# A change to a kernel

A Trainium2 kernel in raw Bass for eight cores. Each change is traced through the code before it is run; then its result is given, and at the end why.

## The inputs

From the reference program:

~~~python
D_MODEL = 1024
BATCH = 1
SEQ = 1024
DEPTH = 1
CONV_CH = D_MODEL
CONV_WIDTH = 31
HEAD_DIM = 128
HEADS_PER_GROUP = 4
ATTN_GROUPS = ((128, 1), (512, 4), (2048, 16))
N_GROUPS = len(ATTN_GROUPS)
N_ATTN_HEADS = HEADS_PER_GROUP * N_GROUPS
ATTN_WIDTH = N_ATTN_HEADS * HEAD_DIM
ATTN_OUT_WIDTH = HEADS_PER_GROUP * HEAD_DIM
BLOCK = 128
D_FF = 2816
EPS = 1e-6
IN_WIDTH = 2 * CONV_CH + 3 * ATTN_WIDTH + 2 * D_MODEL
kernel_name = "hybrid_conformer_dilated_attn_block"
_drawn_inputs = setup_inputs
def setup_inputs(seed: int = 0) -> dict:
    key = jax.random.key(seed)
    ks = jax.random.split(key, 24)
    def w(k, shape, fan_in):
        return jax.random.normal(k, shape, jnp.float32) * (fan_in ** -0.5)
    def gain(k, shape):
        return 1.0 + 0.02 * jax.random.normal(k, shape, jnp.float32)
    def small(k, shape):
        return 0.02 * jax.random.normal(k, shape, jnp.float32)
    Lr = DEPTH
    return {
        "x": jax.random.normal(ks[0], (BATCH, SEQ, D_MODEL), jnp.float32),
        "ffn1_norm": gain(ks[1], (Lr, D_MODEL)),
        "ffn1_w_gate": w(ks[2], (Lr, D_MODEL, D_FF), D_MODEL),
        "ffn1_w_up": w(ks[3], (Lr, D_MODEL, D_FF), D_MODEL),
        "ffn1_w_down": w(ks[4], (Lr, D_FF, D_MODEL), D_FF),
        "mix_norm": gain(ks[5], (Lr, D_MODEL)),
        "w_in": w(ks[6], (Lr, D_MODEL, IN_WIDTH), D_MODEL),
        "conv_dw_kernel": w(ks[7], (Lr, CONV_WIDTH, CONV_CH), CONV_WIDTH),
        "conv_dw_bias": small(ks[8], (Lr, CONV_CH)),
        "conv_ln_gain": gain(ks[9], (Lr, CONV_CH)),
        "conv_ln_bias": small(ks[10], (Lr, CONV_CH)),
        "conv_w_out": w(ks[11], (Lr, CONV_CH, D_MODEL), CONV_CH),
        "attn_w_out": w(ks[12], (Lr, ATTN_OUT_WIDTH, D_MODEL), ATTN_OUT_WIDTH),
        "w_o": w(ks[13], (Lr, D_MODEL, D_MODEL), D_MODEL),
        "ffn2_norm": gain(ks[14], (Lr, D_MODEL)),
        "ffn2_w_gate": w(ks[15], (Lr, D_MODEL, D_FF), D_MODEL),
        "ffn2_w_up": w(ks[16], (Lr, D_MODEL, D_FF), D_MODEL),
        "ffn2_w_down": w(ks[17], (Lr, D_FF, D_MODEL), D_FF),
        "final_norm": gain(ks[18], (D_MODEL,)),
    }
def setup_inputs(seed=0):
    import zlib
    import numpy as np
    out = dict(_drawn_inputs(seed))
    spreads = {}
    factors = {'ffn1_norm': 6.014,
     'mix_norm': 6.257,
     'conv_dw_bias': 34.26,
     'conv_ln_gain': 172.755,
     'conv_ln_bias': 177.68,
     'ffn2_norm': 28.902,
     'final_norm': 24.284}
    for name, (base, spread) in spreads.items():
        noise = np.random.default_rng([zlib.crc32(name.encode()), seed]).standard_normal(out[name].shape)
        drawn = base * np.exp(spread * noise) if base else spread * noise
        out[name] = __import__('jax').numpy.asarray(drawn.astype(out[name].dtype))
    for name, factor in factors.items():
        out[name] = (out[name] * factor).astype(out[name].dtype)
    return out
~~~

## The kernel

This version passes the check below. Parts that the changes do not touch are left out, as marked.

~~~python
from contextlib import ExitStack
import numpy as np
import concourse.bass as bass
from concourse import mybir
F32 = mybir.dt.float32
F32R = mybir.dt.float32r
ALU = mybir.AluOpType
ACT = mybir.ActivationFunctionType
AXX = mybir.AxisListType.X
CORES = 8
P = 128
SEQ = 1024
D_MODEL = 1024
KT = D_MODEL // P
# ... lines 15 to 18 left out
SLOTS = 4
GROUPS = 3
DILATION = (1, 4, 16)
SCALE = float(P) ** -0.5
EPS = 1e-6
MASKED = 1e30
WINDOW = 2 * P
OWN = 3 * P
TOKENS = 704
PART = TOKENS // 2
NEAR = 320
NEAR_EACH = 192
CONV_FROM = 48
# ... lines 32 to 43 stand in the diff
GRANULE = 512
RING = 10
STAGE = 7
# ... lines 47 to 49 left out
for _c, _n in enumerate(CHUNKS):
    for _i in range(_n):
        G_TILE.append(_g)
        D_TILE.append(len(LOADS))
        _w = STAGE if _c else 4
        LOADS.append((_g, _w))
# ... lines 56 to 109 left out
SLAB = 1024
# ... lines 111 to 137 left out
BANK_USES, B_TILE, B_UP, B_DOWN = [], [], [], []
# ... lines 139 to 162 left out
Q_UNIT, Q_T_UNIT, K_UNIT = (0, 1, 3), (2, 4, 5), 6
LAST_PIECES = ((0, 384), (384, 768), (768, 1024))
FROM_ACT = 384
LAST_FEATURES = 4 * (len(FF2) - 1)
def build_block(nc, first_in, x_in, w_slabs, taps_in, consts, slopes_in, dists, final_gain, out):
    with ExitStack() as ctx:
        def alloc(name, shape, dt=F32, scope=ctx):
            return scope.enter_context(nc.sbuf_tensor(name, shape, dt))
# ... lines 171 to 175 left out
        taps = alloc("taps", [P, KT * TAPS])
        const = alloc("const", [P, N_CONST])
        ident = const[:, C_IDENT:C_IDENT + P]
# ... lines 179 to 187 stand in the diff
        neg_max = alloc("neg_max", [P, SLOTS])
        denom = alloc("denom", [P, SLOTS])
        row_sq = alloc("row_sq", [P, 2, 3])
        row_rstd = alloc("row_rstd", [P, 2])
        with ExitStack() as model:
            h_hi = alloc("h_hi", [P, KT, TOKENS], F32R, model)
            h_lo = alloc("h_lo", [P, KT, TOKENS], F32R, model)
            t_hi = alloc("t_hi", [P, 3, 4, PART], F32R, model)
            t_lo = alloc("t_lo", [P, 3, 4, PART], F32R, model)
        with ExitStack() as opening:
            alloc("h_first", [P, 2 * KT * TOKENS], F32, opening)
# ... lines 199 to 218 stand in the diff
            alloc("attention_place", [P, 2 * KT * TOKENS - 6 * SLAB], F32, second)
            f2_hi = alloc("f2_hi", [P, FT, P], F32R, second)
            f2_lo = alloc("f2_lo", [P, FT, P], F32R, second)
            alloc("x_own_place", [P, sum(BLOCKS) * SLOTS * P + D_MODEL - 2 * FT * P], F32, second)
            later_raw = alloc("later_raw", [P, 2 * SLAB], F32, second)
        alloc("h_place", [P, 2 * KT * TOKENS + 24 * PART])
        with ExitStack() as ffn1:
            x_and_norms = alloc("x_and_norms", [P, N_VEC + KT * TOKENS], F32, ffn1)
            vec = x_and_norms[:, 0:N_VEC]
            x_t = x_and_norms[:, N_VEC:].rearrange("p (k t) -> p k t", k=KT)
            first_load = x_and_norms[:, 0:N_VEC + TOKENS]
            f_hi = alloc("f_hi", [P, max(CHUNKS), TOKENS], F32R, ffn1)
# ... lines 231 to 233 left out
            acc = alloc("acc", [P, TOKENS], F32, ffn1)
            half_sum = acc[:, :].rearrange("p (h t) -> p h t", h=2)
        with ExitStack() as mixer:
            alloc("norms_place", [P, N_VEC], F32, mixer)
            with ExitStack() as convolution:
                z = alloc("z", [P, KT, 2, CONV_EACH], F32, convolution)
            with ExitStack() as squares:
                y_square = alloc("y_square", [P, KT, P], F32, squares)
            alloc("z_place", [P, KT, 2, CONV_EACH], F32, mixer)
            with ExitStack() as gating:
                u_gate = alloc("u_gate", [P, 2, 2 * CONV_EACH], F32, gating)
                u_val = alloc("u_val", [P, 2, 2 * CONV_EACH], F32, gating)
# ... lines 246 to 251 stand in the diff
            q_t = [alloc(f"q_t{g}", [P, SLOTS, P], F32, mixer) for g in range(GROUPS)]
            own_hi = alloc("own_hi", [P, KT, P], F32R, mixer)
            own_lo = alloc("own_lo", [P, KT, P], F32R, mixer)
        with ExitStack() as last:
            alloc("norms_kept", [P, N_VEC], F32, last)
            mix_a = alloc("mix_a", [P, D_MODEL], F32, last)
            x2 = mix_a
            mix = alloc("mix", [P, D_MODEL], F32, last)
# ... lines 260 to 266 stand in the diff
            h2_lo = alloc("h2_lo", [P, KT, P], F32R, last)
        ps = ctx.enter_context(nc.psum_tensor("ps", [P, 8, 512], F32))
        def pair(b):
# ... lines 270 to 272 left out
        def bank(n):
            return ps[:, (n + BANK_FROM) % 8, :]
        def parts(ap):
            return ap.rearrange("p (h t) -> p h t", h=2)
        def conv_columns(ap):
            return ap[:, NEAR:TOKENS].rearrange("p (s j) -> p s j", s=2)[:, :, CONV_FROM:NEAR_EACH]
# ... lines 279 to 282 left out
        SET_A, SET_B = (7, 0, 1), (2, 3, 4)
        SCORE_BANKS = (SET_A, SET_A, SET_B, SET_A)
        WEIGHT_BANKS = (SET_A, SET_B, SET_A, SET_B)
# ... lines 286 to 305 left out
        slab_rounded, slab_split, slab_used = sem("slab_rounded"), sem("slab_split"), sem("slab_used")
# ... lines 307 to 320 left out
        v_ready, v_made, k_ready, k_made = sem("v_ready"), sem("v_made"), sem("k_ready"), sem("k_made")
        own_made = sem("own_made")
        q_ready, q_made, q_turned, q_t_made = sem("q_ready"), sem("q_made"), sem("q_turned"), sem("q_t_made")
# ... lines 324 to 328 left out
        scores_ready, biased, max_made, max_negated = (
            sem("scores_ready"), sem("biased"), sem("max_made"), sem("max_negated"))
        exp_made, denom_inverted, p_ready = sem("exp_made"), sem("denom_inverted"), sem("p_ready")
        p_turned, p_t_made = sem("p_turned"), sem("p_t_made")
        o_ready, a_rounded, a_ready = sem("o_ready"), sem("a_rounded"), sem("a_ready")
# ... lines 334 to 344 left out
        down2_ready, most_added, x3_made, gained, out_stored = (
            sem("down2_ready"), sem("most_added"), sem("x3_made"), sem("gained"), sem("out_stored"))
# ... lines 347 to 352 stand in the diff
                return flat(raw[:, 4 * n:4 * n + 4, :])
            if n < N_RAW + 2:
# ... lines 355 to 362 left out
        def raw_slab(s):
            return raw_slot(s // 2)[:, s % 2 * SLAB:(s % 2 + 1) * SLAB]
# ... lines 365 to 393 left out
        def _(sp):
# ... lines 395 to 400 left out
            for d in range(1, N_LOADS):
# ... lines 402 to 406 left out
                if d >= 2:
                    sp.wait_ge(granule_split, sum(LOADS[d - 2]))
# ... lines 409 to 419 left out
            for d in range(N_DMAS):
                if d < N_RAW:
                    sp.wait_ge(granule_split, sum(LOADS[min(N_LOADS - 2 + d, N_LOADS - 1)]))
                else:
                    if d == EXTRA_FROM[0]:
                        sp.wait_ge(v_ready, sum(BLOCKS))
                    if d == EXTRA_FROM[1]:
                        sp.wait_ge(scores_ready, SLOTS * GROUPS)
                    if d == EXTRA_FROM[2]:
                        sp.wait_ge(o_ready, SLOTS)
# ... lines 430 to 441 left out
            sp.dma_start(out[:, FROM_ACT:D_MODEL], mix[:, FROM_ACT:D_MODEL]).then_inc(out_stored, 16)
            sp.wait_ge(out_stored, 32)
        @block.gpsimd
        def _(pool):
# ... lines 446 to 460 left out
            for i in range(KT):
                pool.wait_ge(u_gated, i + 1)
                pool.wait_ge(u_scaled, 2 * i + 2)
                p.tensor_tensor(z[:, i].rearrange("p s j -> p (s j)"), u_val[:, i % 2], u_gate[:, i % 2],
                                ALU.mult).then_inc(z_made, 1)
            pool.wait_ge(o_ready, SLOTS)
            pool.wait_ge(gates_ready, 4)
            pool.dma_start(gain_row[:, :], final_gain.to_broadcast([P, D_MODEL])).then_inc(gain_loaded, 16)
        @block.tensor
        def _(pe):
# ... lines 471 to 476 left out
            def cols(k, width=P):
                return slice(k * width, (k + 1) * width)
            def opened(s, first, before=1):
                first.then_inc(slab_used if s else granule_used, before)
            def wait_bank(b):
                if b >= 8:
                    what, n = BANK_USES[b - 8]
# ... lines 484 to 486 left out
            def both_parts(b, g, k, moving, start, stop):
                hi, lo = w_hi[:, g % RING, cols(k)], w_lo[:, g % RING, cols(k)]
                m_hi, m_lo = moving
                dst = [pair(b)[:, h] for h in range(2)]
# ... lines 491 to 537 left out
            def product(dst, g, n, start, stop):
# ... lines 539 to 541 left out
                for k in range(4):
                    hi, lo = w_hi[:, g % RING, cols(k)], w_lo[:, g % RING, cols(k)]
# ... lines 544 to 593 left out
            def value_slab(g, j, banks):
                s = S_V[g][j]
                pe.wait_ge(slab_split, s + 1)
                for kk in range(2):
                    k = 2 * j + kk
# ... lines 599 to 605 stand in the diff
                            opened(s, first)
                        if k == KT - 1:
                            end.then_inc(v_ready, 1)
# ... lines 609 to 612 left out
            statistics(1, lambda h: bank(4 + h)[:, 0:PART]).then_inc(mean_ready, 1)
            for d in range(KT):
                end = pe.transpose(bank(6 + d // 4)[:, cols(d % 4)], x_t[:, d, OWN:OWN + P], ident)
            end.then_inc(x_turned, 1)
            value_slab(2, 2, (0, 1, 2, 3))
            for i in range(KT):
                for w in range(2):
# ... lines 620 to 628 left out
                    for k in range(KT):
                        first, end = products(two(bank(b)[:, 0:2 * CONV_EACH]), weights(s, cols(k)),
                                              (conv_columns(h_hi[:, k]), conv_columns(h_lo[:, k])), k == 0, k == KT - 1)
                        if k == 0:
                            opened(s, first)
# ... lines 634 to 640 stand in the diff
                elif n < 8:
                    pe.wait_ge(v_made, n - 4 + 1)
                else:
                    wait_read(*UNITS[n - 8])
            def queries(g):
                wait_unit(Q_UNIT[g])
                for j in range(4):
                    s = S_Q[g] + j
                    pe.wait_ge(slab_split, s + 1)
                    for kk in range(2):
                        k = 2 * j + kk
                        first, end = products(bank(4 + Q_UNIT[g]), (own_hi[:, k], own_lo[:, k]),
# ... lines 653 to 656 left out
            def turn_queries(g):
                pe.wait_ge(q_made, g + 1)
                wait_unit(Q_T_UNIT[g])
# ... lines 660 to 678 left out
            for g in (2, 1, 0):
                for m in range(SLOTS):
# ... lines 681 to 683 left out
            def channel_mean(done):
                src = y if done is y_mean_ready else y_square
                for i in range(KT):
                    end = pe.matmul(bank(LN_BANK)[:, 0:P], mean_ones, src[:, i, :], start=(i == 0), stop=(i == KT - 1))
                end.then_inc(done, 1)
# ... lines 689 to 706 stand in the diff
                if m == 3:
                    pe.wait_ge(y_rooted, 1)
                if m >= 2:
                    pe.wait_ge(a_ready, m - 1)
                for n in range(KEYS // P):
                    end = pe.transpose(bank(WEIGHT_BANKS[m][n // 4])[:, cols(n % 4)], s_buf[m % 2][:, cols(n)], ident)
                    if n % 4 == 3 or n == KEYS // P - 1:
# ... lines 714 to 727 stand in the diff
                    first, end = products(bank(banks[h]), left, weights(s, cols(h, 512)), start, stop)
                    if h == 0:
                        opened(s, first)
                    if stop:
                        end.then_inc(done, 1)
            def gate_slabs(w, first, end):
                if first == 0:
                    if w:
                        pe.wait_ge(gates_kept, 2)
                    else:
                        pe.wait_ge(v_made, sum(BLOCKS))
                for k in range(first, end):
                    rows_slab(S_GATES + w * KT + k, (own_hi[:, k], own_lo[:, k]), GATE_BANKS, k == 0, k == KT - 1, gates_ready)
            pe.wait_ge(k_made, SLOTS * GROUPS - 2)
# ... lines 742 to 747 left out
            pe.wait_ge(v_made, BLOCKS[2] + 1)
# ... lines 749 to 753 left out
            attend(0)
            turn_weights(1)
            gate_slabs(0, 4, 6)
# ... lines 757 to 763 stand in the diff
            gate_slabs(1, 0, 2)
            pe.wait_ge(y_squared, 1)
            channel_mean(y_var_ready)
            attend(2)
            gate_slabs(1, 2, 3)
            turn_weights(3)
# ... lines 770 to 776 stand in the diff
            def turn_mixed(j):
                pe.wait_ge(mixed, j + 1)
                if j >= 2:
                    pe.wait_ge(m_ready, j - 1)
                for i in range(2):
                    end = pe.transpose(quarter(TURN_BANK[j])[:, cols(i)], mix[:, cols(2 * j + i)], ident)
# ... lines 783 to 885 left out
        def _(act):
# ... lines 887 to 889 left out
            a.activation(row_rstd[:, 0:1], eps[:, :], ACT.Copy).then_inc(table_loaded, 1)
# ... lines 891 to 897 left out
            def split_to(g):
                while ops_done[0] < len(F_OPS) and F_OPS[ops_done[0]][2] < g:
# ... lines 900 to 910 left out
                    a.activation(ringed(w_hi, first, n, wide), staged(d, at, n, wide), ACT.Copy).then_inc(granule_rounded, n)
                    ops_done[0] += 1
            def split_until(n):
                split_to(G_END)
                for s in range(done[0], min(n, N_SLABS)):
# ... lines 916 to 921 left out
                    a.activation(ring_slab(w_hi, s), raw_slab(s), ACT.Copy).then_inc(slab_rounded, 1)
# ... lines 923 to 947 left out
            a.activation(parts(rstd[:, :]), pair(B_TILE[0] + 4), ACT.Sqrt, bias=eps[:, :]).then_inc(rooted, 1)
            def round_form(n):
                a.activation(form_hi(n), form_temp(n), ACT.Copy).then_inc(form_rounded, 1)
            def round_hidden1(i):
                act.wait_ge(hid_made, i + 1)
                a.activation(f_hi[:, i - FIRST_TILE[chunk_of(i)]], hid, ACT.Copy).then_inc(f_rounded, 1)
# ... lines 954 to 980 left out
            for c, n in enumerate(CHUNKS):
                for i in range(max(PLAIN, FIRST_TILE[c]), FIRST_TILE[c] + n):
# ... lines 983 to 990 left out
                    a.activation(gbuf[:, first_part], part_bank(B_TILE[i] + 1), ACT.Copy).then_inc(p1_kept, 1)
# ... lines 992 to 1011 left out
            for h in range(2):
                a.activation(x_own[:, h * 512:(h + 1) * 512], bank(6 + h), ACT.Copy).then_inc(x_own_made, 1)
# ... lines 1014 to 1025 left out
            act.wait_ge(token_made, len(TOKEN_BLOCKS))
            keep_values(2, 0)
            def keep_queries(g):
# ... lines 1029 to 1032 left out
                else:
                    act.wait_ge(z_made, KT)
                a.activation(q_tok[:, g % 2], bank(4 + Q_UNIT[g]), ACT.Copy,
# ... lines 1036 to 1043 stand in the diff
            keep_queries(2)
            keep_turned_queries(1)
            at_slab(S_K[2])
            keep_turned_queries(2)
            for g in (2, 1, 0):
                for m in range(SLOTS):
# ... lines 1050 to 1054 left out
            def normalise(m):
                act.wait_ge(denom_inverted, m + 1)
# ... lines 1057 to 1070 stand in the diff
            normalise(0)
            at_slab(S_V[1][3])
            keep_values(1, 4)
# ... lines 1074 to 1099 left out
            a.activation(ln_rstd[:, :], bank(LN_BANK)[:, 0:P], ACT.Sqrt, bias=eps[:, :]).then_inc(y_rooted, 1)
# ... lines 1101 to 1110 left out
            a.activation(n_hi[:, :, :], y[:, :, :], ACT.Copy).then_inc(n_rounded, 1)
# ... lines 1112 to 1114 left out
            for j in range(4):
                at_slab(S_CONV + 2 * j + 3)
                act.wait_ge(m_turned, j + 1)
                a.activation(m_hi[:, 2 * j:2 * j + 2, :], quarter(TURN_BANK[j]).rearrange("p (i t) -> p i t", i=2),
                             ACT.Copy).then_inc(m_rounded, 1)
            def row_squares(n, i, lo, hi):
                if n or i:
                    act.wait_ge(row_squared, 2 * n + i)
                a.activation(sq_row[:, 0:hi - lo], x2[:, lo:hi], ACT.Square, accum_out=row_sq[:, n, i:i + 1]).then_inc(
# ... lines 1124 to 1146 left out
            def round_hidden(n):
                tiles = FF2[n] // P
                act.wait_ge(f2_turned, n + 1)
                a.activation(f2_hi[:, 4 * n:4 * n + tiles, :],
                             bank(TURN_BANK[n % 2])[:, 0:FF2[n]].rearrange("p (i t) -> p i t", i=tiles),
                             ACT.Copy).then_inc(f2_rounded, 1)
# ... lines 1153 to 1171 left out
            a.activation(mix[:, 0:FROM_ACT], mix[:, 0:FROM_ACT], ACT.Copy, scale=row_rstd[:, 1:2]).then_inc(final_made[0], 1)
# ... lines 1173 to 1175 left out
        def _(dve):
# ... lines 1177 to 1180 left out
            def split_to(g):
                while ops_done[0] < len(F_OPS) and F_OPS[ops_done[0]][2] < g:
                    d, at, first, n, wide = F_OPS[ops_done[0]]
                    dve.wait_ge(granule_rounded, first + n)
                    v.tensor_tensor(ringed(w_lo, first, n, wide), staged(d, at, n, wide),
                                    ringed(w_hi, first, n, wide).bitcast(F32), ALU.subtract).then_inc(granule_split, n)
                    ops_done[0] += 1
            def split_until(n):
                split_to(G_END)
                for s in range(done[0], min(n, N_SLABS)):
                    dve.wait_ge(slab_rounded, s + 1)
                    v.tensor_tensor(ring_slab(w_lo, s), raw_slab(s), ring_slab(w_hi, s).bitcast(F32),
                                    ALU.subtract).then_inc(slab_split, 1)
# ... lines 1194 to 1196 left out
            def prep(n, d, gain):
                g = vec[:, gain + d:gain + d + 1]
                if n:
                    v.tensor_scalar(h_hi[:, d], x_t[:, d], g, None, ALU.mult).then_inc(prep_rounded, 1)
                dve.wait_ge(prep_rounded, KT * n + d + 1)
                v.scalar_tensor_tensor(h_lo[:, d], x_t[:, d], g, h_hi[:, d].bitcast(F32), ALU.mult,
                                       ALU.subtract).then_inc(prep_ready, 1)
# ... lines 1204 to 1228 left out
            v.reciprocal(rstd[:, :], rstd[:, :]).then_inc(rstd_ready, 1)
            dve.wait_ge(rstd_ready, 1)
            def normalise(dst, k0, n, part):
                for k in range(n):
                    v.scalar_tensor_tensor(dst[:, k], x_t[:, k0 + k, part], vec[:, V_NORM1 + k0 + k:V_NORM1 + k0 + k + 1],
                                           rstd[:, part], ALU.mult, ALU.mult).then_inc(normed, 1)
            def rest_of_form(n):
                dve.wait_ge(form_rounded, n + 1)
                v.tensor_tensor(form_lo(n), form_temp(n), form_hi(n).bitcast(F32), ALU.subtract).then_inc(form_ready, 1)
            def second_half_forms(k0):
# ... lines 1239 to 1243 left out
                v.tensor_tensor(spare(1)[:, k], spare(1)[:, k], half_sum, ALU.subtract).then_inc(t3_made, 1)
                v.tensor_tensor(spare(0)[:, k], half_sum, spare(0)[:, k], ALU.add).then_inc(t2_made, 1)
            for i in range(PLAIN):
                split_to(G_TILE[i] + RING)
                dve.wait_ge(gate_ready, i + 1)
                v.tensor_tensor(parts(gbuf), pair(B_TILE[i]), parts(rstd[:, :]), ALU.mult).then_inc(gate_scaled, 1)
# ... lines 1250 to 1252 left out
                v.tensor_tensor(gbuf, gbuf, rstd[:, :], ALU.mult).then_inc(gate_weighted, 1)
                if i == 1:
                    dve.wait_ge(normed, 8)
                    v.tensor_tensor(spare(0), spare(0), spare(1), ALU.subtract).then_inc(t1_made, 1)
# ... lines 1257 to 1262 left out
                v.tensor_tensor(parts(hid), pair(B_UP[i]), parts(gbuf), ALU.mult).then_inc(hid_made, 1)
# ... lines 1264 to 1273 left out
                v.tensor_tensor(f_lo[:, i], hid, f_hi[:, i].bitcast(F32), ALU.subtract).then_inc(f_ready, 1)
            dve.wait_ge(normed, 16)
            v.tensor_tensor(spare(0), spare(1), spare(0), ALU.subtract).then_inc(t4_made, 1)
# ... lines 1277 to 1299 left out
            def make_hidden(i):
# ... lines 1301 to 1304 left out
                v.tensor_tensor(hid, hid, gbuf, ALU.mult).then_inc(hid_made, 1)
            def rest_of_hidden1(i, f):
                dve.wait_ge(f_rounded, i + 1)
                v.tensor_tensor(f_lo[:, f], hid, f_hi[:, f].bitcast(F32), ALU.subtract).then_inc(f_ready, 1)
            for c, n in enumerate(CHUNKS):
                for i in range(max(PLAIN, FIRST_TILE[c]), FIRST_TILE[c] + n):
# ... lines 1311 to 1319 left out
                    v.tensor_tensor(half_sum[:, 0], part_bank(b), gbuf[:, first_part], ALU.subtract).then_inc(u2_made, 1)
# ... lines 1321 to 1329 left out
                    v.tensor_tensor(hid[:, second_part], half_sum[:, 1], part_bank(b + 3), ALU.subtract).then_inc(c22_made, 1)
                    v.tensor_tensor(gbuf[:, second_part], part_bank(b + 3), half_sum[:, 0],
                                    ALU.subtract).then_inc(t5_made, 1)
# ... lines 1333 to 1342 left out
                last = FIRST_TILE[c] + n - 1
# ... lines 1344 to 1380 left out
            v.reciprocal(rstd[:, :], rstd[:, :]).then_inc(rstd_ready, 1)
# ... lines 1382 to 1389 left out
            def conv_steps(count):
                for n in range(conv_done[0], min(conv_done[0] + count, CONV_STEPS)):
# ... lines 1392 to 1405 left out
                    else:
                        v.scalar_tensor_tensor(y[:, i, :], src, k, y[:, i, :], ALU.mult, ALU.add).then_inc(conv_step, 1)
# ... lines 1408 to 1410 left out
            for i in range(KT):
                at_slab(S_U + 2 * i)
                for w, dst in enumerate((u_gate, u_val)):
# ... lines 1414 to 1418 left out
                    v.tensor_tensor(two(dst[:, i % 2]), two(bank(U_BANK[i % 2][w])[:, 0:2 * CONV_EACH]),
                                    conv_columns(rstd[:, :]), ALU.mult).then_inc(u_scaled, 1)
# ... lines 1421 to 1424 left out
            dve.wait_ge(token_made, len(TOKEN_BLOCKS))
            v.tensor_scalar(half_rstd[:, :], tok_rstd[:, OWN_BLOCK:OWN_BLOCK + 1], 0.5, None, ALU.mult).then_inc(half_made, 1)
            at_slab(S_V[2][3])
            conv_steps(10)
            def keep_keys(g, m):
                (lo, hi), n = SPAN[g], (2 - g) * SLOTS + m
                dve.wait_ge(k_ready, n + 1)
                v.tensor_tensor(k_t[g][:, m, :], bank(4 + K_UNIT + n)[:, 0:hi - lo], rstd[:, lo:hi],
                                ALU.mult).then_inc(k_made, 1)
            at_slab(S_Q[2] + 3)
            for g in (2, 1, 0):
                for m in range(SLOTS):
                    at_slab(S_K[g] + m)
                    keep_keys(g, m)
                    conv_steps(4 * BLOCKS[g] - 4)
# ... lines 1440 to 1443 left out
            def soften(m):
                for g in range(GROUPS):
                    at = slice(KEY_AT[g], KEY_AT[g + 1])
# ... lines 1447 to 1453 stand in the diff
                dve.wait_ge(max_made, m + 1)
                v.tensor_scalar(neg_max[:, m:m + 1], denom[:, m:m + 1], -SCALE, None, ALU.mult).then_inc(max_negated, 1)
            def invert_sum(m):
                dve.wait_ge(exp_made, m + 1)
# ... lines 1458 to 1465 stand in the diff
            conv_steps(9)
            at_slab(S_V[1][1])
# ... lines 1468 to 1490 left out
            v.tensor_tensor(y[:, :, :], y[:, :, :], over_tiles(bank(LN_BANK)[:, 0:P]), ALU.subtract).then_inc(y_centred, 1)
            dve.wait_ge(y_centred, 1)
            v.tensor_tensor(y_square[:, :, :], y[:, :, :], y[:, :, :], ALU.mult).then_inc(y_squared, 1)
# ... lines 1494 to 1499 left out
            v.tensor_tensor(y[:, :, :], y[:, :, :], over_tiles(ln_rstd[:, :]), ALU.mult).then_inc(y_scaled, 1)
            dve.wait_ge(y_scaled, 1)
            for i in range(KT):
                v.tensor_scalar(y[:, i, :], y[:, i, :], vec[:, V_LNG + i:V_LNG + i + 1], vec[:, V_LNB + i:V_LNB + i + 1],
                                ALU.mult, ALU.add).then_inc(y_biased, 1)
# ... lines 1505 to 1509 left out
            v.tensor_tensor(n_lo[:, :, :], y[:, :, :], n_hi[:, :, :].bitcast(F32), ALU.subtract).then_inc(n_ready, 1)
            at_slab(S_ATTN + 3)
            for h in range(2):
# ... lines 1513 to 1515 left out
                v.scalar_tensor_tensor(mix_a[:, at], gates[:, 1, at], 1.0, bank(YA_BANKS[h]), ALU.add,
                                       ALU.mult).then_inc(ya_gated, 1)
            def rest_of_mixed(j):
                dve.wait_ge(m_rounded, j + 1)
                v.tensor_tensor(m_lo[:, 2 * j:2 * j + 2, :], quarter(TURN_BANK[j]).rearrange("p (i t) -> p i t", i=2),
                                m_hi[:, 2 * j:2 * j + 2, :].bitcast(F32), ALU.subtract).then_inc(m_ready, 1)
            for j in range(4):
# ... lines 1523 to 1526 left out
                v.scalar_tensor_tensor(mix[:, at], gates[:, 0, at], 1.0, quarter(YC_BANK[j]), ALU.add,
                                       ALU.mult).then_inc(yc_gated, 1)
# ... lines 1529 to 1535 left out
            def rest_of_h2(j):
                dve.wait_ge(h2_rounded, 2 * j + 2)
                for k in (2 * j, 2 * j + 1):
                    v.scalar_tensor_tensor(h2_lo[:, k, :], quarter(TURN_BANK[j])[:, k % 2 * P:k % 2 * P + P],
                                           vec[:, V_NORM2 + k:V_NORM2 + k + 1], h2_hi[:, k, :].bitcast(F32),
                                           ALU.mult, ALU.subtract).then_inc(h2_ready, 1)
# ... lines 1542 to 1567 left out
            def weigh_hidden(n):
# ... lines 1569 to 1572 left out
                v.scalar_tensor_tensor(f2[:, n % 2, 0:FF2[n]], bank(HIDDEN_BANKS[n % 2][1])[:, 0:FF2[n]], row_rstd[:, 0:1],
                                       g2[:, n % 2, 0:FF2[n]], ALU.mult, ALU.mult).then_inc(f2_made, 1)
            def rest_of_hidden(n):
                tiles = FF2[n] // P
                dve.wait_ge(f2_rounded, n + 1)
                v.tensor_tensor(f2_lo[:, 4 * n:4 * n + tiles, :],
                                bank(TURN_BANK[n % 2])[:, 0:FF2[n]].rearrange("p (i t) -> p i t", i=tiles),
                                f2_hi[:, 4 * n:4 * n + tiles, :].bitcast(F32), ALU.subtract).then_inc(f2_ready, 1)
# ... lines 1581 to 1596 left out
            def close_piece(i):
                lo, hi = LAST_PIECES[i]
# ... lines 1599 to 1602 left out
            def gain_piece(i):
                lo, hi = LAST_PIECES[i]
                dve.wait_ge(x3_made, i + 1)
                v.tensor_tensor(mix[:, lo:hi], x2[:, lo:hi], gain_row[:, lo:hi], ALU.mult).then_inc(gained, 1)
# ... lines 1607 to 1619 left out
            v.tensor_scalar(mix[:, FROM_ACT:D_MODEL], mix[:, FROM_ACT:D_MODEL], row_rstd[:, 1:2], None,
                            ALU.mult).then_inc(final_made[1], 1)
def _shape_constants():
    consts = np.zeros((P, N_CONST), np.float32)
    consts[:, C_IDENT:C_IDENT + P] = np.eye(P)
    consts[:, C_MEAN:C_MEAN + P] = 1.0 / D_MODEL
    slope_cols = np.zeros((P, N_SLOPES), np.float32)
    heads = np.arange(1, SLOTS * GROUPS + 1, dtype=np.float32)
    slopes = np.power(np.float32(2.0), -8.0 * heads / np.float32(SLOTS * GROUPS))
    for m in range(SLOTS):
        for g in range(GROUPS):
            slope_cols[:, m * GROUPS + g] = -slopes[g * SLOTS + m] * DILATION[g] / SCALE
    return consts, slope_cols
def _column_tokens(core):
    end = WINDOW * (core // 2 + 1) + core % 2
    own = end - 2 * np.arange(4 * P, 0, -1)
# ... lines 1636 to 1650 stand in the diff
    gate, up, down = (t[n][0] for n in ("ffn1_w_gate", "ffn1_w_up", "ffn1_w_down"))
    for c, n in enumerate(CHUNKS):
        first = FIRST_TILE[c]
        for i in range(first, first + n):
            g, u = _columns(gate, i * P), _columns(up, i * P)
            half = SLAB // 2
            if i == 0:
                yield np.stack([g.reshape(P, 4, 2 * P), u.reshape(P, 4, 2 * P)], axis=2).reshape(P, 2 * SLAB)
                continue
            yield np.concatenate([g, u] if i < PLAIN else [g[:, :half], u[:, half:], g[:, half:], u[:, :half]], axis=1)
        rows = down[first * P:(first + n) * P].reshape(n, P, KT, P)
# ... lines 1662 to 1666 left out
def _slabs(t):
# ... lines 1668 to 1671 left out
    def pairs_of_rows(first):
        rows = w_in[:, first:first + 512].reshape(4, 2, P, 512)
# ... lines 1674 to 1678 left out
    def values(g):
# ... lines 1680 to 1697 left out
    rows = t["conv_w_out"][0].reshape(2, 4, P, 4, 256)
# ... lines 1699 to 1701 left out
    rows = t["w_o"][0].reshape(2, 4, P, 4, 256)
    for j, half in WO_ORDER:
        yield rows[half, :, :, j].transpose(1, 0, 2).reshape(P, SLAB)
    gate, up, down = (t[n][0] for n in ("ffn2_w_gate", "ffn2_w_up", "ffn2_w_down"))
# ... lines 1706 to 1738 left out
    for core in range(CORES):
# ... lines 1740 to 1752 left out
    for core in range(CORES):
# ... lines 1754 to 1756 left out
~~~

## The check

Each version is built for the chip and then run in the instruction-level simulator with its race detector on. The run must end, and the outputs must be finite and agree with the reference within bounds. A version can fail by a data race, a semaphore race, a deadlock, NaN or inf, wrong values, a read of memory that it has not written, or a refusal by the build. The simulator fills memory that was never written with NaN and refuses most reads of bytes that still belong to an earlier tile.

## Change 1, to the kernel above

~~~diff
--- before.py
+++ after.py
@@ -32,12 +32,20 @@
 CONV_EACH = NEAR_EACH - CONV_FROM
 SPAN = ((NEAR, TOKENS), (P, 4 * P), (0, 4 * P))
 BLOCKS = tuple((hi - lo) // P for lo, hi in SPAN)
-KEYS = sum(hi - lo for lo, hi in SPAN)
-KEY_AT = (0, 384, 768, KEYS)
-TOKEN_BLOCKS = tuple(slice(_t, _t + P) for _t in (0, P, 2 * P, 3 * P, NEAR, NEAR + P, NEAR + 2 * P))
-TOKEN_FROM = (0, 0, 0, 1, 2, 3, 4, 5, 7)
-FIRST_BLOCK = (4, 1, 0)
-OWN_BLOCK = 3
+SCORED = (3 * P, 2 * P, P)
+KEYS = sum(SCORED)
+KEY_AT = (0, 3 * P, 5 * P, KEYS)
+CLASSES = 4
+IN_CLASS = P // CLASSES
+CLASS_ORDER = (0, 2, 1, 3)
+OLDER = slice(P, OWN)
+VALUE_COLUMNS = (tuple(slice(NEAR + b * P, NEAR + (b + 1) * P) for b in range(3)),
+                 (slice(P, OWN, 2), slice(P + 1, OWN, 2), slice(OWN, OWN + P)),
+                 tuple(slice(c, 4 * P, CLASSES) for c in CLASS_ORDER))
+TOKEN_BLOCKS = VALUE_COLUMNS[2] + VALUE_COLUMNS[1] + VALUE_COLUMNS[0]
+FIRST_BLOCK = (7, 4, 0)
+OWN_BLOCK = 6
+TOKEN_FROM = (0, 0, 0, 2, 3, 4, 5, 7, 10)
 CHUNKS = (4, 4, 3, 3, 4, 4)
 PLAIN = CHUNKS[0]
 FIRST_TILE = tuple(sum(CHUNKS[:c]) for c in range(len(CHUNKS)))
@@ -179,9 +187,10 @@
         mean_ones = const[:, C_MEAN:C_MEAN + P]
         slopes = alloc("slopes", [P, N_SLOPES])
         eps = alloc("eps", [P, 1])
-        scores_odd = alloc("scores_odd", [P, KEYS])
-        rstd = scores_odd[:, 0:TOKENS]
-        gain_row = scores_odd[:, 0:D_MODEL]
+        scores_and_gain = alloc("scores_and_gain", [P, D_MODEL])
+        scores_odd = scores_and_gain[:, 0:KEYS]
+        rstd = scores_and_gain[:, 0:TOKENS]
+        gain_row = scores_and_gain[:, 0:D_MODEL]
         f2 = raw[:, 2 * STAGE - 2:2 * STAGE, :]
         tok_rstd = alloc("tok_rstd", [P, len(TOKEN_BLOCKS)])
         half_rstd = alloc("half_rstd", [P, 1])
@@ -199,20 +208,21 @@
             squares1 = alloc("squares1", [P, KT, TOKENS], F32, opening)
         with ExitStack() as attention:
             p_t = alloc("p_t", [P, KEYS], F32, attention)
+            alloc("p_place", [P, 4 * P], F32, attention)
             gates = alloc("gates", [P, 2, D_MODEL], F32, attention)
             a_hi = alloc("a_hi", [P, SLOTS, P], F32R, attention)
             a_lo = alloc("a_lo", [P, SLOTS, P], F32R, attention)
             n_hi = alloc("n_hi", [P, KT, P], F32R, attention)
             n_lo = alloc("n_lo", [P, KT, P], F32R, attention)
             late_raw = alloc("late_raw", [P, 2, 2 * SLAB], F32, attention)
-            alloc("attention_rest", [P, 2 * KT * TOKENS - KEYS - 2 * D_MODEL - 2 * SLOTS * P - 2 * KT * P - 4 * SLAB], F32,
+            alloc("attention_rest", [P, 2 * KT * TOKENS - KEYS - 4 * P - 2 * D_MODEL - 2 * SLOTS * P - 2 * KT * P - 4 * SLAB], F32,
                   attention)
             v_tok = [alloc(f"v_tok{g}", [P, BLOCKS[g], SLOTS * P], F32, attention) for g in range(GROUPS)]
             x_own = alloc("x_own", [P, D_MODEL], F32, attention)
             dist = alloc("dist", [P, KEYS], F32, attention)
             y = alloc("y", [P, KT, P], F32, attention)
         with ExitStack() as values:
-            alloc("values_place", [P, KEYS + 2 * D_MODEL + 2 * SLOTS * P + 2 * KT * P + 4 * SLAB + 768], F32, values)
+            alloc("values_place", [P, 2 * KT * TOKENS], F32, values)
             value_raw = alloc("value_raw", [P, 2, 2 * SLAB], F32, values)
         with ExitStack() as second:
             last_raw = alloc("last_raw", [P, 3, 2 * SLAB], F32, second)
@@ -246,6 +256,7 @@
             with ExitStack() as queries:
                 q_tok = alloc("q_tok", [P, 2, SLOTS * P], F32, queries)
             scores_even = alloc("scores_even", [P, KEYS], F32, mixer)
+            y_pairs = alloc("y_pairs", [P, 4, P], F32, mixer)
             s_buf = (scores_even, scores_odd)
             ln_rstd = alloc("ln_rstd", [P, P], F32, mixer)
             k_t = [alloc(f"k_t{g}", [P, SLOTS, BLOCKS[g] * P], F32, mixer) for g in range(GROUPS)]
@@ -260,7 +271,7 @@
             g2 = mix[:, :].rearrange("p (a b) -> p a b", a=2)
             m_hi = alloc("m_hi", [P, KT, P], F32R, last)
             sq_row = alloc("sq_row", [P, 512], F32, last)
-            alloc("ln_place", [P, KT * 2 * CONV_EACH + KEYS + P - 3 * D_MODEL - 512], F32, last)
+            alloc("ln_place", [P, KT * 2 * CONV_EACH + KEYS + 5 * P - 3 * D_MODEL - 512], F32, last)
             key_raw = alloc("key_raw", [P, 3, 2 * SLAB], F32, last)
             m_lo = alloc("m_lo", [P, KT, P], F32R, last)
             h2_hi = alloc("h2_hi", [P, KT, P], F32R, last)
@@ -347,6 +358,10 @@
         final_made = [sem(f"final_made{h}") for h in range(2)]
         def flat(ap):
             return ap.rearrange("p a b -> p (a b)")
+        def in_order(ap):
+            return ap.rearrange("p (t b c) -> p c b t", b=2, c=2)
+        def in_classes(ap):
+            return ap.rearrange("p (c b t) -> p c b t", b=2, c=2)
         def raw_slot(d):
             n = SLOT[d]
             if n < N_RAW:
@@ -599,7 +614,7 @@
                     if g == 2:
                         pe.wait_ge(prep_ready, KT + k + 1)
                     for b in range(BLOCKS[g]):
-                        t = slice(SPAN[g][0] + b * P, SPAN[g][0] + (b + 1) * P)
+                        t = VALUE_COLUMNS[g][b]
                         first, end = products(bank(banks[b]), (h_hi[:, k, t], h_lo[:, k, t]),
                                               weights(s, cols(kk, 512)), k == 0, k == KT - 1)
                         if kk == 0 and b == 0:
@@ -634,7 +649,7 @@
                     end.then_inc(u_ready, 1)
             value_slab(2, 3, (0, 1, 2, 3))
             def wait_read(what, count):
-                pe.wait_ge({"q": q_made, "q_t": q_t_made, "k": k_made}[what], count)
+                pe.wait_ge({"q": q_made, "q_t": q_t_made, "k": k_made}[what], 2 * count if what == "q_t" else count)
             def wait_unit(n):
                 if n < 4:
                     pe.wait_ge(u_scaled, 2 * (KT - 2) + n + 1)
@@ -689,18 +704,25 @@
             def scores(m):
                 if m == 0:
                     pe.wait_ge(k_made, SLOTS * GROUPS)
-                    pe.wait_ge(q_t_made, GROUPS)
+                    pe.wait_ge(q_t_made, 2 * GROUPS)
                 elif m == 1:
                     pe.wait_ge(biased, GROUPS)
                 elif m == 2:
                     pe.wait_ge(v_made, sum(BLOCKS))
                 else:
-                    pe.wait_ge(p_t_made, 3)
+                    pe.wait_ge(p_t_made, 2)
                     pe.wait_ge(a_ready, 1)
-                for g in range(GROUPS):
-                    end = pe.matmul(bank(SCORE_BANKS[m][g])[:, 0:BLOCKS[g] * P], q_t[g][:, m, :], k_t[g][:, m, :],
-                                    start=True, stop=True)
-                    end.then_inc(scores_ready, 1)
+                near, middle, far = (bank(b) for b in SCORE_BANKS[m])
+                pe.matmul(near[:, 0:3 * P], q_t[0][:, m, :], k_t[0][:, m, :], start=True, stop=True).then_inc(scores_ready, 1)
+                for c in range(2):
+                    rows = cols(c, 2 * IN_CLASS)
+                    pe.matmul(middle[rows, 0:P], q_t[1][:, m, rows], k_t[1][:, m, c:2 * P:2], start=True, stop=True)
+                pe.matmul(middle[:, P:2 * P], q_t[1][:, m, :], k_t[1][:, m, 2 * P:3 * P], start=True, stop=True).then_inc(
+                    scores_ready, 1)
+                for n, c in enumerate(CLASS_ORDER):
+                    rows = cols(n, IN_CLASS)
+                    end = pe.matmul(far[rows, 0:P], q_t[2][:, m, rows], k_t[2][:, m, c:4 * P:CLASSES], start=True, stop=True)
+                end.then_inc(scores_ready, 1)
             def turn_weights(m):
                 pe.wait_ge(p_ready, m + 1)
                 pe.wait_ge(biased, GROUPS * (2, 3, 4, 4)[m])
@@ -714,14 +736,17 @@
                         end.then_inc(p_turned, 1)
             def attend(m):
                 pe.wait_ge(v_made, sum(BLOCKS))
-                pe.wait_ge(p_t_made, 3 * (m + 1))
-                n = 0
-                for g in range(GROUPS):
-                    for b in range(BLOCKS[g]):
-                        end = pe.matmul(bank(WEIGHT_BANKS[m][0])[:, 0:P], v_tok[g][:, b, cols(m)], p_t[:, cols(n)],
-                                        start=(n == 0), stop=(n == KEYS // P - 1))
-                        n += 1
-                end.then_inc(o_ready, 1)
+                pe.wait_ge(p_t_made, 2 * (m + 1))
+                dst = bank(WEIGHT_BANKS[m][0])
+                for b in range(3):
+                    pe.matmul(dst[:, 0:P], v_tok[0][:, b, cols(m)], p_t[:, cols(b)], start=(b == 0), stop=False)
+                for c in range(2):
+                    rows = cols(c, 2 * IN_CLASS)
+                    pe.matmul(dst[:, rows], v_tok[1][:, c, cols(m)], p_t[:, cols(3)][:, rows], start=False, stop=False)
+                for n in range(CLASSES):
+                    rows = cols(n, IN_CLASS)
+                    pe.matmul(dst[:, rows], v_tok[2][:, n, cols(m)], p_t[:, cols(5)][:, rows], start=False, stop=False)
+                pe.matmul(dst[:, 0:P], v_tok[1][:, 2, cols(m)], p_t[:, cols(4)], start=False, stop=True).then_inc(o_ready, 1)
             def rows_slab(s, left, banks, start, stop, done):
                 pe.wait_ge(slab_split, s + 1)
                 for h in range(2):
@@ -757,7 +782,7 @@
             scores(3)
             gate_slabs(0, 6, 8)
             pe.wait_ge(conv_step, CONV_STEPS)
-            pe.wait_ge(p_t_made, 6)
+            pe.wait_ge(p_t_made, 4)
             channel_mean(y_mean_ready)
             attend(1)
             turn_weights(2)
@@ -770,7 +795,7 @@
             gate_slabs(1, 3, 5)
             attend(3)
             gate_slabs(1, 5, 8)
-            pe.wait_ge(p_t_made, 9)
+            pe.wait_ge(p_t_made, 6)
             for k in range(SLOTS):
                 pe.wait_ge(a_ready, k + 1)
                 rows_slab(S_ATTN + k, (a_hi[:, k], a_lo[:, k]), YA_BANKS, k == 0, k == SLOTS - 1, ya_ready)
@@ -1036,8 +1061,10 @@
                              scale=tok_rstd[:, OWN_BLOCK:OWN_BLOCK + 1]).then_inc(q_made, 1)
             def keep_turned_queries(g):
                 act.wait_ge(q_turned, g + 1)
-                a.activation(q_t[g][:, :, :], bank(4 + Q_T_UNIT[g]).rearrange("p (m t) -> p m t", m=SLOTS),
-                             ACT.Copy).then_inc(q_t_made, 1)
+                turned = bank(4 + Q_T_UNIT[g]).rearrange("p (m t b c) -> p m t b c", m=SLOTS, b=2, c=2)
+                sorted_q = q_t[g][:, :, :].rearrange("p m (c b t) -> p m t b c", b=2, c=2)
+                for c in range(2):
+                    a.activation(sorted_q[:, :, :, :, c], turned[:, :, :, :, c], ACT.Copy).then_inc(q_t_made, 1)
             keep_queries(0)
             keep_queries(1)
             keep_turned_queries(0)
@@ -1057,14 +1084,14 @@
                 a.activation(s_buf[m % 2][:, :], s_buf[m % 2][:, :], ACT.Copy,
                              scale=denom[:, m:m + 1]).then_inc(p_ready, 1)
             def keep_turned_weights(m):
-                for n in range(3):
+                for n in range(2):
                     width = min(512, KEYS - 512 * n)
-                    act.wait_ge(p_turned, 3 * m + n + 1)
+                    act.wait_ge(p_turned, 2 * m + n + 1)
                     a.activation(p_t[:, 512 * n:512 * n + width], bank(WEIGHT_BANKS[m][n])[:, 0:width],
                                  ACT.Copy).then_inc(p_t_made, 1)
             def round_output(m):
                 act.wait_ge(o_ready, m + 1)
-                a.activation(a_hi[:, m, :], bank(WEIGHT_BANKS[m][0])[:, 0:P], ACT.Copy).then_inc(a_rounded, 1)
+                a.activation(in_order(a_hi[:, m, :]), in_classes(bank(WEIGHT_BANKS[m][0])[:, 0:P]), ACT.Copy).then_inc(a_rounded, 1)
             at_slab(S_V[1][0])
             exponentials(0)
             at_slab(S_V[1][1])
@@ -1447,7 +1474,7 @@
                     n = m * GROUPS + g
                     dve.wait_ge(scores_ready, n + 1)
                     v.scalar_tensor_tensor(s_buf[m % 2][:, at], dist[:, at], slopes[:, n:n + 1],
-                                           bank(SCORE_BANKS[m][g])[:, 0:BLOCKS[g] * P], ALU.mult,
+                                           bank(SCORE_BANKS[m][g])[:, 0:SCORED[g]], ALU.mult,
                                            ALU.add).then_inc(biased, 1)
                 dve.wait_ge(biased, 3 * (m + 1))
                 v.tensor_reduce(denom[:, m:m + 1], s_buf[m % 2][:, :], AXX, ALU.max).then_inc(max_made, 1)
@@ -1458,8 +1485,8 @@
                 v.reciprocal(denom[:, m:m + 1], denom[:, m:m + 1]).then_inc(denom_inverted, 1)
             def rest_of_output(m):
                 dve.wait_ge(a_rounded, m + 1)
-                v.tensor_tensor(a_lo[:, m, :], bank(WEIGHT_BANKS[m][0])[:, 0:P], a_hi[:, m, :].bitcast(F32),
-                                ALU.subtract).then_inc(a_ready, 1)
+                v.tensor_tensor(in_order(a_lo[:, m, :]), in_classes(bank(WEIGHT_BANKS[m][0])[:, 0:P]),
+                                in_order(a_hi[:, m, :].bitcast(F32)), ALU.subtract).then_inc(a_ready, 1)
             at_slab(S_V[1][0])
             conv_steps(9)
             soften(0)
@@ -1636,15 +1663,18 @@
     return np.concatenate([own, own[NEAR:] - 1])
 def _distances(core):
     tokens = _column_tokens(core)
-    query = tokens[OWN:OWN + P, None]
-    cols = []
-    for g, (lo, hi) in enumerate(SPAN):
-        key = tokens[None, lo:hi]
-        back = query - key
-        steps = back // DILATION[g]
-        valid = (key >= 0) & (back >= 0) & (back % DILATION[g] == 0) & (steps <= P)
-        cols.append(np.where(valid, steps, MASKED))
-    return np.concatenate(cols, axis=1).astype(np.float32)
+    query = tokens[OWN:OWN + P].reshape(IN_CLASS, CLASSES)
+    out = np.empty((P, KEYS), np.float32)
+    for n, c in enumerate(CLASS_ORDER):
+        near, middle, far = VALUE_COLUMNS
+        columns = (near, (middle[c % 2], middle[2]), (far[n],))
+        for g, pieces in enumerate(columns):
+            key = np.concatenate([tokens[piece] for piece in pieces])[None, :]
+            back = query[:, c, None] - key
+            steps = back // DILATION[g]
+            valid = (key >= 0) & (back >= 0) & (back % DILATION[g] == 0) & (steps <= P)
+            out[n * IN_CLASS:(n + 1) * IN_CLASS, KEY_AT[g]:KEY_AT[g + 1]] = np.where(valid, steps, MASKED)
+    return out
 def _columns(w, first):
     return w[:, first:first + P].reshape(KT, P, P).transpose(1, 0, 2).reshape(P, SLAB)
 def _loads(t):
~~~

### Trace

1. Hunks in diff order.
- Constants: `KEYS`, `KEY_AT`, `TOKEN_BLOCKS` (7 to 10), `FIRST_BLOCK`, `OWN_BLOCK`, `TOKEN_FROM`; new `SCORED`, `CLASS_ORDER`, `VALUE_COLUMNS`.
- `scores_and_gain` [P, 1024] holds `scores_odd`, `rstd`, `gain_row`.
- `p_place`, `attention_rest`, `values_place`, `y_pairs`, `ln_place`: layout.
- `in_order`, `in_classes`: views.
- `value_slab`: strided stationary columns.
- `wait_read`: doubled `q_t` count.
- `scores`: matmuls per class; waits on `q_t_made`, `p_t_made`.
- `attend`: products on column subsets; later `p_t_made` waits 4 and 6.
- ACT: `keep_turned_queries` in two halves, `keep_turned_weights` in two pieces, `round_output` reordered.
- DVE: `soften` width, `rest_of_output` reordered.
- Host: `_distances`.

2. Layout. The old `KEYS` is 384 + 384 + 512 = 1280; the new one is 384 + 256 + 128 = 768.
- Attention: `p_t` 768 plus `p_place` 512 gives 1280, so `gates` stays put. `attention_rest` subtracts `KEYS - 4 * P`-style terms totalling the same 1280, so `v_tok` starts at 2·8·704 = 11264 as before.
- `values_place`: the old sum is 1280 + 2048 + 1024 + 2048 + 4096 + 768 = 11264, the new one 11264.
- Mixer: `scores_even` 768 plus `y_pairs` 512 gives 1280. `ln_place`: 1280 + 128 = 768 + 640.
- `y_pairs` is not used in the printed lines. Nothing grows, since `scores_and_gain` falls from 1280 to 1024.

3. What moved? `x_own` ends at 11264 + 5120 + 1024 = 17408. `dist` is 17408 to 18176, and `y` 18176 to 19200 instead of 18688 to 19712. Does another overlay now reach `y` unguarded? `later_raw` starts at 11264 + 6144 = 17408 and ends at 19456. It covered the old `dist` and the first 768 floats of the old `y`, so its loads already had to follow the last use of `y`. `value_raw` ends at 15360 and does not reach. The form buffers `t_lo` end at 19712; they belong to FFN1, and `y` is first written by convolution steps that need `z`, itself made from `u_ready` products behind FFN1 on the in-order PE. The new bytes of `y` are covered by those chains.

4. `rstd` shares bytes with `scores_odd`. `soften(1)` writes it on DVE after `keep_keys`, which reads `rstd`; the overlap existed before in the same bytes. `gain_row` spans 1024 floats, past `scores_odd` at 768. Its DMA waits `o_ready` SLOTS; `attend(3)` follows every transpose of weights, so the scores are dead by then.

5. Query order. Source index is 4t + 2b + c, destination 64c + 32b + t. Positions 0–31 hold residue 0 (c=0,b=0), 32–63 residue 2, 64–95 residue 1, 96–127 residue 3. `CLASS_ORDER = (0, 2, 1, 3)` agrees. The source for one c has free strides m 128, t 4, b 2; the destination m 128, t 1, b 32. That is three free dims, within the 4-D tensor layout. The two halves write all 128 positions per head.

6. Does the middle group take the right keys? Columns step two tokens, so dilation 4 is two columns and a key shares the query's column parity. Rows 0–63 (residues 0, 2) are even, rows 64–127 odd. For c=1, `k_t[1][:, m, 1:256:2]` is 128 columns, absolute 129 to 383. `VALUE_COLUMNS[1][1] = slice(129, 384, 2)` is the same list. The own block is absolute 384 to 511, kept whole with the mask removing the other parity. The reach of 128 steps is 256 columns, from 384 back to 128: covered.

7. The far group: dilation 16 is eight columns, hence the same residue mod 4, and 384 mod 4 is 0. n=1, c=2: `2:512:4` gives 128 columns, and `v_tok[2][:, 1]` comes from `slice(2, 512, 4)`. n=3, c=3 gives 3 to 511, in bounds. `_distances` fills rows 32n with `(middle[c % 2], middle[2])` and `far[n]`, in the order of the score columns 384, 256, 128. Query rows are reshaped (32, 4) with column c, matching step 5.

8. PSUM writes in `scores`. Outputs start at partitions 0/64 and 0/32/64/96, which the Trainium skill's TensorE page permits as column tiles. `middle[rows, 0:P]` twice, then `middle[:, P:2 * P]` with `start=True`: does the last one destroy the first? The PSUM page says `first_mm` clears bits and not data; no later matmul accumulates there, so the 128 earlier columns remain readable. `scores_ready` rises three times per head, on the final matmul of each group, and matmuls complete in order, so earlier tiles have landed. `soften` reads exactly 384, 256, 128 written columns.

9. `attend`: `b == 0` has `start=True` over all 128 partitions and columns 0–127, setting every bit. The subsets `dst[:, rows]` add with `start=False`, and the closing full-width matmul carries `stop=True` and `o_ready`. Chunks: near 0–2, middle older 3, middle own 4, far 5. Columns `rows` of chunk 3 meet `v_tok[1][:, c]`, those of chunk 5 meet `v_tok[2][:, n]`. All six chunks and ten value blocks are used.

10. Counts. Six transposes raise `p_turned` at n=3 and n=5, two per head. ACT waits `2 * m + n + 1` with widths 512 and 256; head 0 waits 1, 2, head 3 waits 7, 8. `attend(m)` waits 2(m+1): 2 to 8. `scores(3)` waits 2, the waits before the channel mean and attention output 4 and 6; the old 3, 6, 9 were the same head ends. `q_t_made` ends at 6 = `2 * GROUPS`, and `wait_read` doubles only that name. Overwriting `p_t` still follows the last matmul through `o_ready`; the ACT call order there is in left-out lines.

11. Token statistics: `TOKEN_BLOCKS` lists far 0–3, middle 4–6, near 7–9, agreeing with `FIRST_BLOCK = (7, 4, 0)`; index 6 is the own columns, `OWN_BLOCK`. `tok_rstd` is sized by the length. Consumers wait `token_made` at `len(TOKEN_BLOCKS)` = 10, and `TOKEN_FROM` ends at 10. The producing loop is left out, so it remains the unseen part.

12. Output order. `in_classes` walks PSUM 64c + 32b + t, and `in_order` writes 4t + 2b + c: the inverse of step 5. `rest_of_output` uses one PSUM input and reads `a_hi` through the same view, after `a_rounded`. Three free dims fit `s3s3d3_tt`.

13. Forecast: no fault follows from the printed lines. The riskiest new access is the piecewise accumulation in `attend`; it is closed by `start=(b == 0)` over the full width and the final `start=False, stop=True` matmul carrying `o_ready`. A remaining doubt is the hidden token loop with three blocks in its last step.

Verdict before the run: it passes the check (chance of passing: 82 in 100).

### Result

The version passed the check. It also gave the right result on a Trainium2 chip.

## Why change 1 passed

A near version failed with a data race:

~~~text
RaceCondition: Single-core race (core 0)
WRITE(last_raw) without proper synchronization with prior op WRITE(late_raw) that updates slab_loaded3 to 48, but this WRITE only waited on slab_loaded3 >= 32. Both are SDMA packets (numbered per (queue, engine) ring, over the whole run, in the order their producers registered them): prior is packets on HWDGE queue of SP (qSPDynamicHW) engines 0,1,2,3,4,5,6,7,8,9,10,11,12,13,14,15 (#111 on engine 0); current is packets on HWDGE queue of SP (qSPDynamicHW) engines 0,1,2,3,4,5,6,7,8,9,10,11,12,13,14,15 (#116 on engine 0): same ring (engine 0), but no packet from #111 up to (not including) #116 ca [cut]
[cut]
~~~

From that version to this one:

~~~diff
--- before.py
+++ after.py
@@ -209,4 +209,5 @@
         with ExitStack() as attention:
             p_t = alloc("p_t", [P, KEYS], F32, attention)
+            alloc("p_place", [P, 4 * P], F32, attention)
             gates = alloc("gates", [P, 2, D_MODEL], F32, attention)
             a_hi = alloc("a_hi", [P, SLOTS, P], F32R, attention)
@@ -215,5 +216,5 @@
             n_lo = alloc("n_lo", [P, KT, P], F32R, attention)
             late_raw = alloc("late_raw", [P, 2, 2 * SLAB], F32, attention)
-            alloc("attention_rest", [P, 2 * KT * TOKENS - KEYS - 2 * D_MODEL - 2 * SLOTS * P - 2 * KT * P - 4 * SLAB], F32,
+            alloc("attention_rest", [P, 2 * KT * TOKENS - KEYS - 4 * P - 2 * D_MODEL - 2 * SLOTS * P - 2 * KT * P - 4 * SLAB], F32,
                   attention)
             v_tok = [alloc(f"v_tok{g}", [P, BLOCKS[g], SLOTS * P], F32, attention) for g in range(GROUPS)]
~~~

The place most easily broken is the overlay behind `p_t`. `KEYS` falls from 1280 to 768, and without a filler the tiles from `gates` to `late_raw` would slide down 512 floats; `attention_rest`, sized by `- KEYS`, would grow by as much and hold `v_tok` in place.

`late_raw` follows `p_t`, `gates` (2048), `a_hi` and `a_lo` (1024), and `n_hi` and `n_lo` (2048). With `alloc("p_place", [P, 4 * P], F32, attention)` it starts at 768 + 512 + 5120 = 6400. `last_raw`, which begins the `second` overlay of the same space, is `[P, 3, 2 * SLAB]`: 0 to 6144. They are disjoint by 256 floats.

The near version lacked `p_place`. There `late_raw` started at 5888, so floats 5888 to 6144 were shared. Its message names exactly that pair: a write of `last_raw` that waited for `slab_loaded3 >= 32`, while the `late_raw` write brings it to 48. Both loads are on the SP queue. The message rejects the same ring as an order, and the Trainium skill's page on DMA bandwidth and descriptors says that the same queue does not order a DMA's write after an earlier DMA's write; a wait on the first one's full count does.

`attention_rest` subtracts the extra `4 * P`, so `v_tok` still starts at 11264. In the kernel before the change, `KEYS` of 1280 alone gave 6400.

The trace in hindsight. The forecast was right. Step 2 decided it: `p_t` plus `p_place` is 1280, so the tiles behind stay put. It placed only `gates` and `v_tok`; no step set `late_raw` (from 6400) against `last_raw` (to 6144), and step 13 named `attend` as the riskiest access instead.

Step 2 is false in "Nothing grows": `tok_rstd` goes from 7 to 10 columns, since `TOKEN_BLOCKS` lists 4 + 3 + 3. The 256 floats saved in `scores_and_gain` outweigh it.

Step 10 left the ACT call order, and steps 11 and 13 the token loop, to left-out lines; the pass settles both for the checker, and the right result on a chip agrees with it.

To carry over. When a constant that sizes the first tile of an overlay shrinks, recompute the start and end of each later tile there against tiles of the other overlays on the same bytes, DMA landing buffers above all, because the queue does not order the writes of two loads on it, and a wait on the earlier load's full count does.
